# A change to a kernel

A Trainium2 kernel in raw Bass. Each change is traced through the code before it is run; then its result is given, and at the end why.

## The inputs

From the reference program:

~~~python
D_MODEL = 1024
BATCH = 1
SEQ = 256
DEPTH = 1
CHUNK = 64
Q_BLOCK = 128
SB_HEADS = 8
SB_HEAD_DIM = 64
DA_HEADS = 4
DA_HEAD_DIM = 64
SB_WIDTH = SB_HEADS * SB_HEAD_DIM
DA_WIDTH = DA_HEADS * 2 * DA_HEAD_DIM
IN_WIDTH = 3 * SB_WIDTH + 3 * DA_WIDTH
N_BRANCH = 2
ROPE_THETA = 500000.0
ROPE_DIM = DA_HEAD_DIM // 4
D_FF = ((8 * D_MODEL // 3 + 255) // 256) * 256
EPS = 1e-6
NEG_INF = -1e30
DEPTH_2 = 2
N_A = DEPTH_2 // 2
N_B = DEPTH_2 - N_A
RMS_EPS = 1e-6
FOX_HEADS = 16
FOX_HEAD_DIM = D_MODEL // FOX_HEADS
FOX_WIDTH = FOX_HEADS * FOX_HEAD_DIM
MLA_HEADS = 16
MLA_NOPE = 64
MLA_ROPE = 32
MLA_V = 64
KV_RANK = 4 * MLA_V
Q_RANK = 12 * MLA_V
ROPE_THETA_2 = 10000.0
D_FF_2 = ((8 * D_MODEL // 3 + 255) // 256) * 256
_drawn_inputs = setup_inputs
def setup_inputs(seed=0):
    out = dict(first_inputs(seed))
    for name, value in second_inputs(seed + 1).items():
        if name != "x":
            out[name + "_2"] = value
    return out
def setup_inputs(seed=0):
    import zlib
    import numpy as np
    out = dict(_drawn_inputs(seed))
    spreads = {}
    factors = {'g_q': 4.433,
     'g_k': 5.702,
     'lam_q1': 8.0,
     'lam_k2': 2.751,
     'g_sub': 4.644,
     'b_gate': 8.0,
     'g_ffn': 3.568,
     'attn_norm_2': 6.24,
     'ffn_norm_2': 3.477,
     'kv_norm_2': 8.0,
     'ckv_norm_2': 8.0,
     'cq_norm_2': 8.0,
     'final_norm_2': 2.785}
    for name, (base, spread) in spreads.items():
        noise = np.random.default_rng([zlib.crc32(name.encode()), seed]).standard_normal(out[name].shape)
        drawn = base * np.exp(spread * noise) if base else spread * noise
        out[name] = __import__('jax').numpy.asarray(drawn.astype(out[name].dtype))
    for name, factor in factors.items():
        out[name] = (out[name] * factor).astype(out[name].dtype)
    return out
~~~

## The kernel

This version passes the check below. Parts that the changes do not touch are left out, as marked.

~~~python
from contextlib import ExitStack
import numpy as np
import concourse.bass as bass
from concourse import mybir
P = 128
TOK = 256
D = 1024
NC = D // P
DFF = ((8 * D // 3 + 255) // 256) * 256
NG = DFF // 256
SLAB = 1024
SLOTS = 6
# ... lines 13 to 18 stand in the diff
NORMS = 7
LAMBDA_INIT = 0.2
TWO_PI = (6.28125, 0.0019350051879882812, 3.0199157663e-07)
SB, DA, GATE, BRANCH, WOUT, FFN1 = 0, 12, 24, 40, 48, 56
FOX = FFN1 + 6 * NG
FOXO = FOX + 24
FFN2 = FOXO + 8
DQ = FFN2 + 6 * NG
KVA = DQ + 6
G0 = KVA + 3
UK = G0 + 3
UV = UK + 2
GAP = UV + 2
KROPE = KVA + 2
UQ = GAP + 1
MLAO = UQ + 9
FFN3 = MLAO + 8
NSLAB = FFN3 + 6 * NG
V_GAIN = 0
V_BGATE = 64
V_CKV = 80
V_CQ = 82
V_GQ = 88
V_GK = 89
V_GSUB = 90
V_LAM = 91
V_BF = V_LAM + 256
V_WF = V_BF + 16
V_END = V_WF + 128
C_ID = 0
C_ONES = 128
C_PAIR = 256
C_ROT = 384
C_TRI = 512
C_NEG = 640
C_TRIF = 768
C_MCHUNK = 1024
C_MCAUSAL = 1408
C_COS = 1792
C_SIN = 2048
C_COLS = 2304
C_END = 2307
SB_AT = {DA + 3 * c: c for c in range(4)}
# ... lines 62 to 67 left out
def trunk(nc, xT_d, slab_d, vec_d, con_d, pos_d, out_d):
    f32, f32r, i32 = mybir.dt.float32, mybir.dt.float32r, mybir.dt.int32
    ALU, ACT = mybir.AluOpType, mybir.ActivationFunctionType
    with ExitStack() as ctx:
        def sb(name, shape, dt=f32):
            return ctx.enter_context(nc.sbuf_tensor(name, shape, dt))
        def sem(name):
            return ctx.enter_context(nc.semaphore(name))
# ... lines 76 to 80 left out
        a_hi, a_lo = a_pair[:, :, 0:TOK], a_pair[:, :, TOK:2 * TOK]
# ... lines 82 to 89 left out
        sq = sb("sq", [P, 2 * TOK])
# ... lines 91 to 93 left out
        sumsq = sb("sumsq", [P, TOK])
# ... lines 95 to 101 left out
        bank = [ctx.enter_context(nc.psum_tensor(f"bank{i}", [P, 512], f32)) for i in range(8)]
        def span(t, a, n):
            return t[:, a:a + n]
# ... lines 105 to 107 left out
        sb_v = span(arena, 2048, 1024).rearrange("p (t n) -> p t n", t=2)
        da_q, da_k = chunks(arena, 3072, 4), chunks(arena, 4096, 4)
        da_v = span(arena, 5120, 1024).rearrange("p (t n) -> p t n", t=2)
        gates = chunks(arena, 6144, 16)
        fox_q, fox_k = chunks(arena, 0, 8), chunks(arena, 2048, 8)
        fox_v = span(arena, 4096, 2048).rearrange("p (t n) -> p t n", t=2)
        mla_q, mla_k = chunks(arena, 0, 16), chunks(arena, 4096, 16)
        mla_v = span(arena, 8192, 2048).rearrange("p (t n) -> p t n", t=2)
        eps_v = span(arena, 8192, TOK)
        k_rope = span(arena, 3840, TOK)
# ... lines 118 to 122 left out
        sp_hi, sp_lo = (span(arena_r, at, 1024).rearrange("p (e n) -> p e n", e=2) for at in (4096, 5120))
        osq_hi, osq_lo = span(arena_r, 4096, TOK), span(arena_r, 5120, TOK)
        tri = span(arena_r, 6144, 2 * P)
        pick = sb("pick", [P, HEADS], f32r)
        decay = span(arena_r, 6144, 384)
# ... lines 128 to 131 left out
        wf = span(vec, V_WF, 128).rearrange("p (k h) -> p k h", h=HEADS)
        wf_split = sb("wf_split", [P, NC, 32], f32r)
        wf_hi, wf_lo = wf_split[:, :, 0:16], wf_split[:, :, 16:32]
        ident = span(con, C_ID, P)
        ones = span(con, C_ONES, P)
        eps = span(con, C_COLS, 1)
# ... lines 138 to 150 left out
        sum_done, r_ready, col_ready = sem("sum_done"), sem("r_ready"), sem("col_ready")
# ... lines 152 to 187 left out
        sq_made, sq_added, sq_first = sem("sq_made"), sem("sq_added"), sem("sq_first")
# ... lines 189 to 194 left out
        def latent(i):
            if i < 6:
                return span(vec, V_CQ + i, 1), cq_hi[:, i, :], cq_lo[:, i, :]
            return span(vec, V_CKV + i - 6, 1), ckv_hi[:, i - 6, :], ckv_lo[:, i - 6, :]
        def lat_bank(i):
            return half((4, 0, 1, 2)[i % 4], 0)
        def gain(m, c):
            return span(vec, V_GAIN + 8 * m + c, 1)
        def half(b, i):
            return bank[b][:, i * TOK:(i + 1) * TOK]
# ... lines 205 to 211 left out
        def soft_bank(g):
            if g < HEADS:
                return bank[4 if g % 2 else 6]
            k = (g - HEADS) // 2
            if g % 2:
                return bank[3 if 2 * k < MLA_ROWS else 4]
            return bank[6]
# ... lines 219 to 223 left out
        def da_pair(side, j):
            return span(arena, (3072, 4096)[side] + 2 * TOK * j, 2 * TOK)
        PAIR_SUMS = ((1, 0), (0, 0), (1, 1), (0, 1))
        def pair_bank(side, j):
            return bank[(1, 0)[side] if j else 3]
# ... lines 229 to 255 left out
        def add_index(m):
            return 7 * m + (6 if m > 4 else 0)
# ... lines 258 to 340 left out
                sp.dma_start(out_d[:, c:c + count, :], outT[:, c:c + count, :]).then_inc(out_done, 16)
            sp.wait_ge(out_done, 16 * len(OUT_PARTS))
        @block.tensor
        def _(pe):
            def mm(out, lhsT, rhs, start):
                return nc.tensor.matmul(out, lhsT, rhs, start=start, stop=True, skip_group_check=True)
            def by_weights(slot, col, out, x_hi, x_lo, start):
                hi, lo = w_hi[:, slot, col:col + P], w_lo[:, slot, col:col + P]
                mm(out, hi, x_hi, start)
                mm(out, hi, x_lo, False)
                return mm(out, lo, x_hi, False)
            def by_tokens(hi, lo, out, x_hi, x_lo, start):
                mm(out, x_hi, hi, start)
                mm(out, x_lo, hi, False)
                return mm(out, x_hi, lo, False)
            def first_column_slabs(n, outs, m):
                pe.wait_ge(lo_made, n + len(outs))
                def product(i, k, low):
                    slot, w = (n + i) % SLOTS, slice(k * P, k * P + P)
                    if low:
                        return mm(outs[i], w_hi[:, slot, w], a_lo[:, k, :], False)
                    mm(outs[i], w_hi[:, slot, w], a_hi[:, k, :], k == 0)
                    mm(outs[i], w_lo[:, slot, w], a_hi[:, k, :], False)
                for k in range(NC + 1):
                    if k < NC:
                        pe.wait_ge(ahi_ready, 8 * m + k + 1)
                        product(0, k, False)
                    if k:
                        if len(outs) == 2:
                            product(1, k - 1, False)
                        pe.wait_ge(alo_ready, 8 * m + k)
                        last = [product(i, k - 1, True) for i in range(len(outs))]
                for ins in last:
                    ins.then_inc(slab_done, 1)
            def very_first_slabs():
                for i, ks in ((0, range(0, 4)), (0, range(4, 6)), (1, range(0, 4)), (0, range(6, 8)), (1, range(4, 8))):
                    for k in ks:
                        if k == 0:
                            pe.wait_ge(half_lo[i], 1)
                        if k == 4:
                            pe.wait_ge(lo_made, i + 1)
                        pe.wait_ge(alo_ready, k + 1)
# ... lines 383 to 391 stand in the diff
                last.then_inc(slab_done, 1)
            def stacked_slab(n, out, hi, lo):
                pe.wait_ge(lo_made, n + 1)
                for k in range(NC):
                    w = w_hi[:, n % SLOTS, k * P:k * P + P]
                    mm(out, w, hi[:, k, :], k == 0)
                    last = mm(out, w, lo[:, k, :], False)
                last.then_inc(slab_done, 1)
            def row_slab(n, slot, x_hi, x_lo, first, free={}, order=range(NC), between=None):
                pe.wait_ge(lo_made, n + 1)
                for c in order:
                    if c in free:
                        pe.wait_ge(*free[c])
                    if between and c == 2:
                        between()
                    last = by_weights(slot, c * P, acc(c), x_hi, x_lo, first and c % 2 == 0)
                last.then_inc(slab_done, 1)
            def last_rows(n, xs, hi_ready, lo_ready, head=4):
                def ended(c, last):
                    if c in (1, 3, 5):
                        last.then_inc(acc_done, 1)
                s0, s1 = n % SLOTS, (n + 1) % SLOTS
                x_hi, x_lo = xs[1]
                pe.wait_ge(*lo_ready[0])
                pe.wait_ge(lo_made, n + 1)
                for c in range(head):
                    by_weights(s0, c * P, acc(c), *xs[0], False)
                pe.wait_ge(*hi_ready[1])
                pe.wait_ge(lo_made, n + 2)
                for c in range(head):
                    mm(acc(c), w_hi[:, s1, c * P:c * P + P], x_hi, False)
                    mm(acc(c), w_lo[:, s1, c * P:c * P + P], x_hi, False)
                pe.wait_ge(*lo_ready[1])
                for c in range(head):
                    ended(c, mm(acc(c), w_hi[:, s1, c * P:c * P + P], x_lo, False))
                for c in range(head, NC):
                    for j, slot in enumerate((s0, s1)):
                        last = by_weights(slot, c * P, acc(c), *xs[j], False)
                        if c == NC - 1:
                            last.then_inc(slab_done, 1)
# ... lines 432 to 444 stand in the diff
                slot = n % SLOTS
                if c < 4:
                    if J:
                        pe.wait_ge(qk_taken, 4 * J + c - 3)
                    first = J in (0, 4) and c == 0
                    if first and J:
                        first_column_slabs(n, [half(QK_BANK[i], 0) for i in range(2)], m)
                    elif first:
                        very_first_slabs()
                    elif J not in (0, 4) or c != 1:
                        column_slab(n, slot, qk_half(J, c))
                    return
                pe.wait_ge(lo_made, n + 1)
                if J and c == 4:
                    pe.wait_ge(v_taken, J)
                if J == 3 and c == 4:
                    pe.wait_ge(q_factor, 1)
                for k in range(4):
                    w = slice(k * TOK, (k + 1) * TOK)
                    for t in range(2):
                        x = (slice(None), 4 * (c - 4) + k, slice(t * P, t * P + P))
                        last = by_tokens(w_hi[:, slot, w], w_lo[:, slot, w], half(V_BANK, t), a_hi[x], a_lo[x],
                                         c == 4 and k == 0 and t == 0)
                last.then_inc(slab_done, 1)
            def sb_scores(c):
                pe.wait_ge(qk_taken, 8)
                if c:
                    pe.wait_ge(a_exp, 2 * c)
                rows = (slice(0, 64), slice(64, 128))
                for e, r in enumerate(rows):
                    mm(bank[6 + e][:, 0:256], sb_k[r, c, 0:P], sb_q[r, c, :], True)
                for e, r in enumerate(rows):
                    mm(bank[6 + e][:, 256:384], sb_k[r, c, P:TOK], sb_q[r, c, P:TOK], False).then_inc(z_done, 1)
            def sb_between(c):
                if c == 0:
                    pe.wait_ge(tri_made, 1)
                    pe.wait_ge(pad_clear, 2)
                for e in range(2):
                    b = bank[6 + e]
                    pe.wait_ge(sp_low, 2 * c + e + 1)
                    for part in (sp_hi, sp_lo):
                        mm(b[:, 0:384], tri[:, 0:P], part[:, e, 0:384], False)
                    for part in (sp_hi, sp_lo):
# ... lines 488 to 504 left out
            def da_norm_sum(i):
# ... lines 506 to 509 left out
                if side:
                    mm(pair_bank(side, j)[:, :], con[:, C_PAIR:C_PAIR + P], sq[:, :], True).then_inc(pair_sum, 1)
                    return
                pe.wait_ge(k_factor, j + 1)
                for c in range(2):
                    for t in range(2):
                        last = mm(pair_bank(side, j)[:, 4 * c + t:4 * c + t + 3:2], sq[:, c * TOK + t * P:c * TOK + t * P + P],
                                  con[:, C_PAIR:C_PAIR + P:64], True)
                last.then_inc(pair_sum, 1)
            def da_scores(h):
# ... lines 520 to 522 left out
                for e in range(2):
                    r = slice(64 * e, 64 * e + 64)
                    mm(bank[6 + e][:, 0:128], da_q[r, h, 0:P], da_k[r, h, 0:P], True)
                    last = mm(bank[6 + e][:, 128:384], da_q[r, h, P:TOK], da_k[r, h, :], False)
# ... lines 527 to 531 left out
            def da_turn(h):
# ... lines 533 to 535 left out
                turn(soft_p[:, 0, :], bank[0]).then_inc(dt_done, 1)
# ... lines 537 to 573 left out
                pe.wait_ge(s_taken, HEADS + 2 * k)
                for g in (2 * k, 2 * k + 1):
                    for out, of_q, of_k in TILES:
                        last = mm(soft_bank(HEADS + g)[:, out], mla_q[:, g, of_q], mla_k[:, g, of_k], out.start == 0)
                    last.then_inc(s_done, 1)
            def turned(g):
                pe.wait_ge(p_ready, g + 1)
                if g:
                    pe.wait_ge(t_taken, g)
                turn(soft_p[:, g % 2, :], bank[7]).then_inc(t_done, 1)
            def outputs(k):
                if k < 8:
                    pe.wait_ge(v_taken, 4 + k // 2 + 1)
                pe.wait_ge(t_taken, 2 * k + 2)
                if k:
                    pe.wait_ge(o_lo, k)
                pair_values(fox_v if k < 8 else mla_v, k % 8, half(5, 0), o_done)
            def attend(n):
                for at, steps in ((SB_AT, {3: sb_values, 0: sb_scores, 2: sb_between}),
                                  (DA_AT, {0: da_scores, 2: da_turn, 3: da_values, 5: da_out_sum})):
                    for lag, step in steps.items():
                        if n - lag in at:
                            step(at[n - lag])
                if n - 3 in FOX_AT:
                    outputs(FOX_AT[n - 3])
                if n in FOX_AT:
                    fox_scores(FOX_AT[n])
                if n - 1 in FOX_AT:
                    turned(2 * FOX_AT[n - 1])
                if n - 2 in FOX_AT:
                    turned(2 * FOX_AT[n - 2] + 1)
            def mla_attend(n):
                if n == MLA_LAST + 2:
                    outputs(15)
                elif n - 3 in MLA_AT and n != MLA_LAST + 3:
                    if n == 3:
                        pe.wait_ge(uv_taken, 2)
                    outputs(8 + MLA_AT[n - 3])
                if n == MLA_LAST + 1:
                    turned(HEADS + 14)
                elif n - 2 in MLA_AT and n != MLA_LAST + 2:
                    turned(HEADS + 2 * MLA_AT[n - 2])
                if n in MLA_AT:
# ... lines 617 to 625 stand in the diff
                last.then_inc(slab_done, 1)
            def ff(p):
                return ff_hi[:, p, :], ff_lo[:, p, :]
            def ffn_round(f, base, i, last=False):
                n, q = base - 1 + 6 * i, 22 * f + 2 * i
                slot = [(base - 1 + c) % SLOTS for c in range(6)]
                for p in range(2):
                    pe.wait_ge(gu_taken, q + p - 1)
                    wide_slab(n + 3 * p, slot[3 * p], bank[4 + 2 * p])
                    pe.wait_ge(ff_made, q + p - 1)
                    if last and p:
                        column_slab(n + 4, slot[4], half(7, 0))
                    else:
                        wide_slab(n + 3 * p + 1, slot[3 * p + 1], bank[5 + 2 * p])
                    if p == 0:
                        pe.wait_ge(fflo_ready, q)
                        row_slab(n + 2, slot[2], *ff(1), False)
                if last:
                    last_rows(n + 5, [ff(0), ff(1)],
                              *([(done, q + 1), (done, q + 2)] for done in (ffhi_ready, fflo_ready)))
                    return
                pe.wait_ge(fflo_ready, q + 1)
                row_slab(n + 5, slot[5], *ff(0), False)
            def ffn(f, base):
                q = 22 * f
# ... lines 651 to 658 stand in the diff
                row_slab(base + 4, (base + 4) % SLOTS, *ff(0), True)
                with pe.Fori(1, NG - 1) as i:
                    ffn_round(f, base, i)
                ffn_round(f, base, NG - 1, last=True)
            def rows_out(base, xs, hi_ready, lo_ready, free={}, head=4):
                for c in range(NC - 2):
                    pe.wait_ge(*lo_ready(c))
                    row_slab(base + c, (base + c) % SLOTS, *xs(c), c == 0, {} if c else free)
                    attend(base + c)
                for n in range(base + NC - 2, base + NC + 2):
                    attend(n)
                last_rows(base + NC - 2, *([of(NC - 2), of(NC - 1)] for of in (xs, hi_ready, lo_ready)), head)
            pe.wait_ge(warm_ready, 1)
            for _ in range(WARM):
                mm(half(7, 0), soft_t[:, 0, 0:P], soft_t[:, 0, 0:TOK], True)
            for J in range(2):
                for c in range(6):
                    n = SB + 6 * J + c
                    qkv_slab(J, c, n, 0)
                    if n == 4:
                        norm_sum(0)
            for J in range(2, 4):
                for c in range(6):
                    n = DA + 6 * (J - 2) + c
                    qkv_slab(J, c, n, 0)
                    if J == 3 and c in (0, 2):
                        da_norm_sum(c // 2)
                    attend(n)
            for c in range(16):
                n = GATE + c
                if c >= 2:
                    pe.wait_ge(g_taken, c - 1)
                else:
                    pe.wait_ge(qk_taken, 16)
                column_slab(n, n % SLOTS, half(GATE_BANK[c % 2], 0))
                if c < 2:
                    da_norm_sum(2 + c)
                attend(n)
            for s in range(8):
                n, (j, side) = BRANCH + s, branch(s)
                if s == 0:
                    pe.wait_ge(sbo_lo, 4)
                    pe.wait_ge(g_taken, 15)
# ... lines 702 to 706 left out
                    pe.wait_ge(branch_taken, s - 1)
                pe.wait_ge(lo_made, n + 1)
                hi, lo, b = (ob_hi, ob_lo, branch_bank(s)) if side else (oa_hi, oa_lo, branch_bank(s))
                for e in range(2):
                    for k in range(4):
                        last = by_weights(n % SLOTS, k * TOK + e * P, half(b, e), hi[:, k, :], lo[:, k, :], k == 0)
                last.then_inc(slab_done, 1)
                attend(n)
            rows_out(WOUT, lambda c: (b_hi[:, c, :], b_lo[:, c, :]), lambda c: (mhi_ready, c // 2 + 1),
                     lambda c: (mlo_ready, c // 2 + 1), head=2)
            ffn(0, FFN1)
            for J in range(4, 8):
                for c in range(6):
                    n = FOX + 6 * (J - 4) + c
                    qkv_slab(J, c, n, 2)
                    if n == FOX + 1:
                        pe.wait_ge(wf_ready, 1)
                        for k in range(NC):
                            mm(bank[7][0:32, TOK:2 * TOK], wf_split[:, k, :], a_hi[:, k, :], k == 0)
                            last = mm(bank[7][0:32, TOK:2 * TOK], wf_split[:, k, :], a_lo[:, k, :], False)
                        last.then_inc(f_raw, 1)
                    if n == FOX + 2:
                        norm_sum(2)
                    if n == FOX + 4:
                        pe.wait_ge(f_turned, 1)
                        for t in range(2):
                            last = nc.tensor.transpose(bank[7][:, 32 * t:32 * t + 32],
                                                       tmp[0:32, 0, t * P:(t + 1) * P], ident[0:32, 0:32])
                        last.then_inc(f_done, 1)
                    if n == FOX + 5:
                        pe.wait_ge(f_ready, 1)
                        out = bank[7][0:16, 256:512]
                        mm(bank[7][0:16, 128:256], forget[:, 64:80], con[:, C_TRIF:C_TRIF + P], True)
                        mm(out, forget[:, 64:80], con[:, C_TRIF:C_TRIF + TOK], True)
                        mm(out[:, P:TOK], forget[:, 80:96], con[:, C_TRIF:C_TRIF + P], False).then_inc(c_done, 1)
                    attend(n)
            rows_out(FOXO, lambda c: (fo_hi[:, c, :], fo_lo[:, c, :]), lambda c: (o_hi, c + 1),
                     lambda c: (o_lo, c + 1), free={0: (qk_taken, 32), 6: (v_taken, 8)})
            ffn(1, FFN2)
            for i in range(9):
                n = DQ + i
                if i >= 4:
                    pe.wait_ge(latlo_ready, i - 3)
# ... lines 750 to 762 stand in the diff
                    mm(half(7, 0), ones, sumsq[:, :], True).then_inc(latsum_done, 1)
            def keys_slab(e):
                m, banks = UK + e, kv_banks(e)
                if e:
                    pe.wait_ge(rope_ready, 2)
                else:
                    pe.wait_ge(latlo_ready, 8)
                pe.wait_ge(lo_made, m + 1)
                for k in range(2):
                    for c in range(4):
                        last = by_weights(m % SLOTS, 512 * k + P * c, half(banks[c // 2], c % 2),
                                          ckv_hi[:, k, :], ckv_lo[:, k, :], k == 0 and c % 2 == 0)
                last.then_inc(slab_done, 1)
            def values_slab(e):
                m, banks = UV + e - 2, kv_banks(e)
                pe.wait_ge(uk_taken, e - 1)
                if e == 3:
                    pe.wait_ge(uq_nope, 2)
                pe.wait_ge(lo_made, m + 1)
                for k in range(2):
                    for t in range(2):
                        w, x = slice(512 * k, 512 * k + 512), (slice(None), k, slice(t * P, t * P + P))
                        last = by_tokens(w_hi[:, m % SLOTS, w], w_lo[:, m % SLOTS, w],
                                         bank[banks[t]][:, :], ckv_hi[x], ckv_lo[x], k == 0)
                last.then_inc(slab_done, e - 1)
            def uq_step(step):
                n, out, pair = uq_slab(step), uq_bank(step), 2 * int(step[1]) + (step[0] == "B")
                if step == "R0":
                    pe.wait_ge(latlo_ready, 6)
                elif step[0] == "R":
                    pe.wait_ge(uk_taken, 2)
                    pe.wait_ge(uq_rotated, int(step[1]))
                elif pair < 2:
                    pe.wait_ge(ff_made, 22 * 2)
                elif pair < 5:
                    pe.wait_ge(uv_taken, (1, 1, 2)[pair - 2])
                else:
                    pe.wait_ge(uq_nope, 2 * pair - 4)
                pe.wait_ge(lo_made, n + 1)
                for b in range(6):
                    last = by_weights(n % SLOTS, b * P, out, cq_hi[:, b, :], cq_lo[:, b, :], b == 0)
                last.then_inc(slab_done, 1)
            uq_step("R0")
            pe.wait_ge(sq_added, add_index(5))
            pe.wait_ge(latr_ready, 1)
            mm(half(7, 0), ones, sumsq[:, :], True).then_inc(latsum_done, 1)
# ... lines 809 to 818 left out
            for c in range(NC):
                pe.wait_ge(o_lo, 8 + c + 1)
                n, hi, lo = MLAO + c, mo_hi[:, c, :], mo_lo[:, c, :]
                if c == 0:
                    row_slab(n, n % SLOTS, hi, lo, True, {0: (uq_nope, 12), 2: (uq_nope, 14), 4: (uq_nope, 16),
                                                          6: (s_taken, HEADS + 12)}, (0, 1, 2, 3, 6, 7, 4, 5))
                elif c < NC - 1:
                    row_slab(n, n % SLOTS, hi, lo, False,
                             between=(lambda: turned(HEADS + 15)) if MLA_ROWS + c == MLA_LAST + 2 else None)
                else:
                    pe.wait_ge(lo_made, n + 1)
                    for out in range(NC):
                        last = by_weights(n % SLOTS, out * P, acc(out), hi, lo, False)
# ... lines 832 to 837 left out
            for i, pair in enumerate((sumsq[:, :], sq[:, 0:TOK])):
                pe.wait_ge(fin_added, i + 1)
                mm(half(7, 0), ones, pair, i == 0)
            pe.wait_ge(pool_added, 1)
            mm(half(7, 0), ones, sq[:, TOK:2 * TOK], False)
            for c in (6, 7):
                pe.wait_ge(fin_squared, c + 1)
                last = mm(half(7, 0), ones, squared[:, c, :], False)
            last.then_inc(sum_done, 1)
        @block.scalar
        def _(act):
# ... lines 849 to 853 left out
            def split_hi(n, slot, turn):
                act.wait_ge(loaded[slot], 16 * (turn + 1))
                nc.scalar.activation(w_hi[:, slot, :], stage[:, slot, :], ACT.Copy).then_inc(hi_made, 1)
            def next_hi(n):
                m = n + SLOTS
                if m < NSLAB:
                    act.wait_ge(slab_done, n + 1)
                    act.wait_ge(loaded[m % SLOTS], 16 * (m // SLOTS + 1))
                    if m in UQ_STEP:
# ... lines 863 to 866 left out
                        hi, raw = uq_packed(w_hi, step), uq_raw(step)
                    elif m == KROPE:
                        hi, _, raw = rope_parts(m)
                    else:
                        cols = (slice(None), m % SLOTS, slice(0, 8 if m == GAP else SLAB))
                        hi, raw = w_hi[cols], stage[cols]
                    nc.scalar.activation(hi, raw, ACT.Copy).then_inc(hi_made, 1)
            def inverse_rms(out, sums, count):
                chain(nc.scalar.activation(out, sums, ACT.Ln, scale=1.0 / count, bias=eps[0:out.shape[0], :]))
# ... lines 876 to 882 left out
            def square(x, index):
                if index >= 2:
                    act.wait_ge(sq_added, index - 1)
                nc.scalar.activation(sq[:, (index % 2) * TOK:(index % 2 + 1) * TOK], x, ACT.Square
                                     ).then_inc(sq_made, 1)
            def squares(m, chunks_):
                for c in chunks_:
                    if c == 0:
                        nc.scalar.activation(sumsq[:, :], xT[:, c, :], ACT.Square).then_inc(sq_first, 1)
                    else:
                        square(xT[:, c, :], add_index(m) + c - 1)
            def norm_start(m):
                for c in range(NC):
                    act.wait_ge(x_ready, 8 * (m - 1) + c + 1)
                    nc.scalar.activation(a_hi[:, c, :], xT[:, c, :], ACT.Copy, scale=gain(m, c)
                                         ).then_inc(ahi_ready, 1)
                    squares(m, (c,))
            def norm_end(m):
                act.wait_ge(sum_done, m + 1)
# ... lines 902 to 910 left out
            def latent_split(i):
                raw, (g, hi, _) = lat_bank(i), latent(i)
# ... lines 913 to 915 left out
                if i in (0, 6):
                    nc.scalar.activation(sumsq[:, :], raw, ACT.Square).then_inc(sq_first, 1)
                else:
                    square(raw, add_index(5) - 6 + (i - 1 if i < 6 else 5))
                nc.scalar.activation(hi, raw, ACT.Copy, scale=g).then_inc(lathi_ready, 1)
            def sb_log(c):
                for e in range(2):
                    act.wait_ge(z_done, 2 * c + e + 1)
                    t = soft_s[:, e, :]
                    chain(nc.scalar.activation(t, bank[6 + e][:, 0:384], ACT.Abs))
# ... lines 926 to 932 left out
            def sb_exp(c):
                for e in range(2):
                    act.wait_ge(incl_done, 2 * c + e + 1)
                    nc.scalar.activation(soft_t[:, e, :], bank[6 + e][:, 0:384], ACT.Exp).then_inc(a_exp, 1)
# ... lines 937 to 948 left out
            def da_turned(h):
                act.wait_ge(dt_done, h + 1)
                nc.scalar.activation(soft_t[:, h % 2, :], bank[0][:, 0:384], ACT.Copy).then_inc(dt_taken, 1)
# ... lines 952 to 973 left out
            def turned(g):
                act.wait_ge(t_done, g + 1)
                nc.scalar.activation(soft_t[:, g % 2, :], bank[7][:, 0:384], ACT.Copy).then_inc(t_taken, 1)
# ... lines 977 to 1047 left out
            def ffn_round(f, base, i, last=False):
                for c in range(5 if last else 6):
                    n, slot, q, p = base - 1 + 6 * i + c, (base - 1 + c) % SLOTS, 22 * f + 2 * i + c // 3, c // 3
# ... lines 1051 to 1060 left out
                    if not last or n + SLOTS < NSLAB:
                        act.wait_ge(slab_done, n + 1)
                        split_hi(n + SLOTS, slot, i + (base - 1 + c) // SLOTS + 1)
# ... lines 1064 to 1079 left out
            def x_hi(c):
                nc.scalar.activation(a_hi[:, c, :], xT[:, c, :], ACT.Copy, scale=gain(0, c)).then_inc(ahi_ready, 1)
# ... lines 1082 to 1100 left out
            def pair_squares(i):
                side, j = PAIR_SUMS[i]
                act.wait_ge(qk_taken, 16 if j else 12)
                nc.scalar.activation(sq[:, :], da_pair(side, j), ACT.Square).then_inc(pair_sq, 1)
# ... lines 1105 to 1130 left out
            def gates_out(c):
                act.wait_ge(g_taken, c + 2)
                for i in (c, c + 1):
                    nc.scalar.activation(gates[:, i, :], gates[:, i, :], ACT.Sigmoid, bias=span(vec, V_BGATE + i, 1)
# ... lines 1135 to 1163 left out
            for n in range(FOX, FOXO):
# ... lines 1165 to 1172 left out
                if n == FOX + 5:
                    act.wait_ge(c_done, 1)
                    act.wait_ge(pick_ready, 4)
                    for r in (0, 64):
                        last = nc.scalar.activation(decay[r:r + 16, :], bank[7][0:16, 128:512], ACT.Copy)
# ... lines 1178 to 1185 left out
            for i in range(9):
# ... lines 1187 to 1197 left out
                if i == 8:
                    act.wait_ge(slab_done, n + 1)
                    nc.scalar.activation(tmp[64:128, 1, :], lat_bank(i)[0:64, :], ACT.Copy).then_inc(rope_moved, 1)
# ... lines 1201 to 1213 left out
            def values_out(e):
                act.wait_ge(slab_done, UV + e - 1)
                act.wait_ge(latcol_ready, 1)
                for t in range(2):
                    last = nc.scalar.activation(mla_v[:, t, 512 * (e - 2):512 * (e - 1)],
                                                bank[kv_banks(e)[t]][:, :], ACT.Copy, scale=r_col[:, t:t + 1])
# ... lines 1220 to 1264 left out
        def _(dve):
# ... lines 1266 to 1274 left out
            def minus_hi(out, a, hi):
                return nc.vector.tensor_tensor(out, a, hi.bitcast(f32), ALU.subtract)
            def split_lo(n, slot):
                dve.wait_ge(hi_made, n + 1)
                minus_hi(w_lo[:, slot, :], stage[:, slot, :], w_hi[:, slot, :]).then_inc(lo_made, 1)
            def next_lo(n):
                m = n + SLOTS - LAG
                if m < NSLAB:
# ... lines 1283 to 1286 left out
                    elif m == KROPE:
                        hi, low_part, raw = rope_parts(m)
                        parts = low_part, raw, hi
# ... lines 1290 to 1293 left out
            def scaled_lo(out, x, g, hi):
                return nc.vector.scalar_tensor_tensor(out, x, g, hi.bitcast(f32), ALU.mult, ALU.subtract)
# ... lines 1296 to 1303 left out
            def norm_start(m, last_slab):
                def low(c):
                    dve.wait_ge(ahi_ready, 8 * m + c + 1)
                    scaled_lo(a_lo[:, c, :], xT[:, c, :], gain(m, c), a_hi[:, c, :]).then_inc(alo_ready, 1)
# ... lines 1308 to 1335 left out
            def sb_softplus(c):
                for e in range(2):
                    dve.wait_ge(z_log, 2 * c + e + 1)
                    chain(nc.vector.scalar_tensor_tensor(soft_p[:, e, :], bank[6 + e][:, 0:384], 0.0,
# ... lines 1340 to 1354 left out
            def da_max(h):
# ... lines 1356 to 1358 left out
                for e in range(2):
                    for t, cols in enumerate(TILES):
                        last = masked_max(2 * e + t, bank[6 + e], C_MCHUNK, soft_s[:, e, :], cols)
# ... lines 1362 to 1408 left out
            def out_low(k):
                hi, lo = (fo_hi, fo_lo) if k < 8 else (mo_hi, mo_lo)
                dve.wait_ge(o_hi, k + 1)
                minus_hi(lo[:, k % 8, :], half(5, 0), hi[:, k % 8, :]).then_inc(o_lo, 1)
# ... lines 1413 to 1536 left out
            def x_lo(c):
                dve.wait_ge(ahi_ready, c + 1)
                scaled_lo(a_lo[:, c, :], xT[:, c, :], gain(0, c), a_hi[:, c, :]).then_inc(alo_ready, 1)
# ... lines 1540 to 1545 left out
            def lambdas():
                dve.wait_ge(in_vec, 16)
                for e in range(2):
                    q, k = (span(vec, V_LAM + 128 * e + 64 * i, 64) for i in range(2))
# ... lines 1550 to 1553 left out
                nc.vector.tensor_scalar(g_sub, span(vec, V_GSUB, 1), 1.0 - LAMBDA_INIT, None, ALU.mult)
# ... lines 1555 to 1573 left out
            chain(nc.vector.tensor_scalar(g_k, span(vec, V_GK, 1), 0.125, None, ALU.mult))
# ... lines 1575 to 1591 left out
            def rotated(side, j):
# ... lines 1593 to 1595 left out
                else:
                    dve.wait_ge(pair_sq, 2 * j + 2)
                    last = nc.vector.scalar_tensor_tensor(x, x, span(vec, V_GQ, 1), table(C_COS), ALU.mult, ALU.mult)
# ... lines 1599 to 1636 left out
            for s in range(8):
# ... lines 1638 to 1645 left out
                times(gated, bank[branch_bank(s)][:, :].rearrange("p (c t) -> p c t", t=TOK), gated
# ... lines 1647 to 1669 left out
            for n in range(FOX, FOXO):
# ... lines 1671 to 1677 left out
                if n == FOX + 4:
                    dve.wait_ge(f_raw, 1)
                    column(3)
                    times(tmp[0:32, 0, :], bank[7][0:32, TOK:2 * TOK], rB[0:32, :]).then_inc(f_turned, 1)
                if n == FOX + 5:
                    dve.wait_ge(f_done, 1)
                    for part in range(2):
                        for t in range(2):
                            out = forget[:, 16 * t:16 * t + 16]
                            last = nc.vector.tensor_tensor(
                                out, bank[7][:, 32 * t + 16 * part:32 * t + 16 * part + 16],
                                out if part else span(vec, V_BF, 16), ALU.add)
# ... lines 1690 to 1698 left out
                if n == FOX + 5:
                    dve.wait_ge(chi_ready, 1)
                    for a in (0, 64):
                        minus_hi(decay[a + 32:a + 48, :], bank[7][0:16, 128:512], decay[0:16, :]
# ... lines 1703 to 1713 left out
            for i in range(9):
# ... lines 1715 to 1718 left out
                if i == 2:
                    dve.wait_ge(sum_done, 5)
                    nc.vector.tensor_scalar(eps_v, half(7, 0), EPS / D, EPS * EPS, ALU.mult, ALU.add
                                            ).then_inc(epsv_ready, 1)
                for j in {0: (), 1: (0, 1), 8: ()}.get(i, (i,)):
                    g, hi, lo = latent(j)
                    dve.wait_ge(lathi_ready, j + 1)
                    scaled_lo(lo, lat_bank(j), g, hi).then_inc(latlo_ready, 1)
# ... lines 1727 to 1730 left out
                if i == 8:
                    both = tmp[64:128, 1, :]
                    dve.wait_ge(rope_moved, 1)
                    nc.vector.tensor_tensor(both, lat_bank(8)[64:128, :], both, ALU.add).then_inc(rope_summed, 1)
# ... lines 1735 to 1742 left out
            def keys_out(e):
                dve.wait_ge(latr_ready, 2)
                dve.wait_ge(slab_done, UK + e + 1)
                for c in (0, 2):
                    src = bank[kv_banks(e)[c // 2]]
# ... lines 1748 to 1785 left out
            def add_squares(c, out):
                dve.wait_ge(fin_squared, c + 2)
                nc.vector.tensor_tensor(out, squared[:, c, :], squared[:, c + 1, :], ALU.add).then_inc(fin_added, 1)
            for c in range(NC):
                residual(6, c, NSLAB - 1)
                if c == 3:
                    add_squares(0, sumsq[:, :])
                if c == 5:
                    add_squares(2, sq[:, 0:TOK])
# ... lines 1795 to 1801 left out
                times(outT[:, c:c + count, :], gained[:, c:c + count, :],
                      rB[:, :].unsqueeze(1).to_broadcast([P, count, TOK])).then_inc(out_ready, 1)
        @block.gpsimd
        def _(pool):
            def below(t):
                t = t.rearrange("p (b t) -> p b t", b=3)[:, 0:3:2, :]
                return nc.gpsimd.affine_select(out=t, in_=t, compare_op=ALU.is_gt, fill=0.0, base=0,
                                               pattern=[[0, 2], [1, P]], channel_multiplier=-1)
            def add_squares(start, count, first):
                pool.wait_ge(sq_first, first)
                for i in range(start, start + count):
                    pool.wait_ge(sq_made, i + 1)
                    if i:
                        pool.wait_ge(sq_added, i)
                    nc.gpsimd.tensor_tensor(sumsq[:, :], sumsq[:, :], sq[:, (i % 2) * TOK:(i % 2 + 1) * TOK],
                                            ALU.add).then_inc(sq_added, 1)
            nc.gpsimd.memset(soft_t[:, 0, 0:TOK], 0.0).then_inc(warm_ready, 1)
            add_squares(0, 7, 1)
            nc.gpsimd.memset(tmp[:, 0:4, :], 0.0).then_inc(swap_clear, 1)
            nc.gpsimd.memset(g_swapped, 0.0).then_inc(g_clear, 1)
            for part in (sp_hi, sp_lo):
                nc.gpsimd.memset(part[:, :, 384:512].bitcast(f32), 0.0).then_inc(pad_clear, 1)
            for c in range(4):
                for e in range(2):
                    pool.wait_ge(a_exp, 2 * c + e + 1)
                    below(soft_t[:, e, :]).then_inc(a_masked, 1)
            for h in range(4):
                pool.wait_ge(osq_made, h + 1)
                if h == 0:
                    pool.wait_ge(pair_sum, 4)
                nc.gpsimd.tensor_tensor(sq[:, 0:TOK], o_raw[:, h % 2, :], o_raw[:, h % 2, :], ALU.mult).then_inc(osq_full, 1)
                pool.wait_ge(osq_full, h + 1)
                pool.wait_ge(do_taken, h + 1)
                nc.gpsimd.tensor_tensor(osq_lo, sq[:, 0:TOK], osq_hi.bitcast(f32), ALU.subtract).then_inc(osq_low, 1)
            for m in range(1, 5):
                add_squares(add_index(m), 7, m + 1)
                if m == 1:
                    pool.wait_ge(slab_done, WOUT + NC)
                    nc.gpsimd.memset(decay[:, :].bitcast(f32), 0.0)
                    nc.gpsimd.memset(pick[:, :].bitcast(f32), 0.0).then_inc(pick_clear, 1)
                    pool.wait_ge(pick_clear, 1)
                    for a in range(0, P, 32):
                        nc.gpsimd.tensor_copy(pick[a:a + 16, :], ident[a:a + 16, a:a + 16]).then_inc(pick_ready, 1)
# ... lines 1845 to 1851 stand in the diff
    con = np.zeros((P, C_END), np.float32)
    p, f = np.arange(P)[:, None], np.arange(P)[None, :]
    con[:, C_ID:C_ID + P] = p == f
    con[:, C_ONES:C_ONES + P] = 1
    con[:, C_PAIR:C_PAIR + P] = p // 64 == f // 64
    half = ROPE_DIM // 2
    for m in range(P):
        if m % 64 < half:
            con[m + half, C_ROT + m] = -1
        elif m % 64 < ROPE_DIM:
            con[m - half, C_ROT + m] = 1
    con[:, C_TRI:C_TRI + P] = -1.0 * (p >= f)
    con[:, C_NEG:C_NEG + P] = -1
    con[:, C_TRIF:C_TRIF + P] = -8.0 * (p <= f)
    con[:, C_TRIF + P:C_TRIF + TOK] = -8
    for at, seen in ((C_MCHUNK, f // 64 <= p // 64), (C_MCAUSAL, f <= p)):
        for b in (0, 2):
            con[:, at + b * P:at + (b + 1) * P] = np.where(seen, 0, -1e30)
    inv = np.float32(500000.0) ** (-np.arange(0, ROPE_DIM, 2, dtype=np.float32) / np.float32(ROPE_DIM))
    ang = (np.arange(TOK, dtype=np.float32)[None, :] * inv[:, None]).astype(np.float32)
    con[:, C_COS:C_COS + TOK] = 1
    for m in range(P):
        if m % 64 < ROPE_DIM:
            con[m, C_COS:C_COS + TOK] = np.cos(ang[m % half])
            con[m, C_SIN:C_SIN + TOK] = np.sin(ang[m % half])
    con[:, C_COLS] = EPS
    inv = np.float32(10000.0) ** (-np.arange(0, 16, dtype=np.float32) * np.float32(2.0) / np.float32(32))
    con[64:, C_COLS + 1] = np.tile(inv, 4)
    con[64:, C_COLS + 2] = np.repeat([1, 1, -1, 1], 16)
    return con
def _slabs(a):
    def blocks(w, k, n):
        return w.reshape(k, P, n).transpose(1, 0, 2).reshape(P, k * n)
    def cols(w, n0):
        return blocks(w[:, n0:n0 + P], 8, P)
    def qkv(w, at, width, j):
        q, k, v = at + 256 * j, at + width + 256 * j, at + 2 * width + 256 * j
        yield from (cols(w, q), cols(w, q + P), cols(w, k), cols(w, k + P))
        yield from (blocks(w[512 * e:512 * e + 512, v:v + 256], 4, 256) for e in range(2))
    def rows(w):
        return [w[P * c:P * c + P] for c in range(NC)]
    def ffn(gate, up, down):
        for i in range(NG):
# ... lines 1895 to 1953 left out
~~~

## The check

Each version is built for the chip and then run in the instruction-level simulator with its race detector on. The run must end, and the outputs must be finite and agree with the reference within bounds. A version can fail by a data race, a semaphore race, a deadlock, NaN or inf, wrong values, a read of memory that it has not written, or a refusal by the build. The simulator fills memory that was never written with NaN and refuses most reads of bytes that still belong to an earlier tile.

## Change 1, to the kernel above

~~~diff
--- before.py
+++ after.py
@@ -13,6 +13,7 @@
 LAG = 2
 HALF = SLAB // 2
 WARM = 6
+SUM_AT = 2
 EPS = 1e-6
 ROPE_DIM = 16
 HEADS = 16
@@ -383,9 +384,11 @@
                         last = by_weights(i, k * P, half(QK_BANK[i], 0), a_hi[:, k, :], a_lo[:, k, :], k == 0)
                     if ks[-1] == 7:
                         last.then_inc(slab_done, 1)
-            def column_slab(n, slot, out, hi=a_hi, lo=a_lo, kv=False):
+            def column_slab(n, slot, out, hi=a_hi, lo=a_lo, kv=False, sums=None):
                 pe.wait_ge(lo_made, n + 1)
                 for k in range(NC):
+                    if sums and k == SUM_AT:
+                        norm_sum(sums)
                     if kv:
                         pe.wait_ge(blo_ready, k + 1)
                     last = by_weights(slot, k * P, out, hi[:, k, :], lo[:, k, :], k == 0)
@@ -432,13 +435,6 @@
                     ended(c, last)
             def norm_sum(m):
                 pe.wait_ge(in_con, 16)
-                if m == 5:
-                    last = add_index(m) + 6
-                    pe.wait_ge(sq_added, last)
-                    mm(half(7, 0), ones, sumsq[:, :], True)
-                    pe.wait_ge(sq_made, last + 1)
-                    mm(half(7, 0), ones, span(sq, last % 2 * TOK, TOK), False).then_inc(sum_done, 1)
-                    return
                 pe.wait_ge(sq_added, add_index(m) + 7)
                 mm(half(7, 0), ones, sumsq[:, :], True).then_inc(sum_done, 1)
             def qkv_slab(J, c, n, m):
@@ -617,9 +613,11 @@
                     mla_scores(MLA_AT[n])
                 if n - 2 in MLA_AT and n != MLA_LAST + 2:
                     turned(HEADS + 2 * MLA_AT[n - 2] + 1)
-            def wide_slab(n, slot, out):
+            def wide_slab(n, slot, out, sums=None):
                 pe.wait_ge(lo_made, n + 1)
                 for k in range(NC):
+                    if sums and k == SUM_AT:
+                        norm_sum(sums)
                     w = slice(k * P, k * P + P)
                     mm(out[:, :], w_hi[:, slot, w], a_pair[:, k, :], k == 0)
                     last = mm(out[:, 0:TOK], w_lo[:, slot, w], a_hi[:, k, :], False)
@@ -651,8 +649,9 @@
                 if f:
                     pe.wait_ge(ff_made, q)
                 first_column_slabs(base, [half(4, 0), half(5, 0)], 2 * f + 1)
-                norm_sum(2 * f + 1)
-                wide_slab(base + 2, (base + 2) % SLOTS, bank[6])
+                if f == 0:
+                    norm_sum(1)
+                wide_slab(base + 2, (base + 2) % SLOTS, bank[6], 2 * f + 1 if f else None)
                 pe.wait_ge(r_ready, 2 * f + 2)
                 wide_slab(base + 3, (base + 3) % SLOTS, bank[7])
                 pe.wait_ge(fflo_ready, q + 1)
@@ -750,13 +749,11 @@
                 if i == 0:
                     first_column_slabs(n, [lat_bank(0), lat_bank(1)], 4)
                 elif 2 <= i < 6:
-                    column_slab(n, n % SLOTS, lat_bank(i))
+                    column_slab(n, n % SLOTS, lat_bank(i), sums=4 if i == 2 else None)
                 elif i == 8:
                     stacked_slab(n, lat_bank(i), b_hi, b_lo)
                 elif i >= 6:
                     column_slab(n, n % SLOTS, lat_bank(i), b_hi, b_lo, kv=i == 6)
-                if i == 1:
-                    norm_sum(4)
                 if i == 6:
                     pe.wait_ge(sq_added, add_index(5) - 1)
                     pe.wait_ge(epsv_ready, 1)
@@ -1845,7 +1842,7 @@
                         pool.wait_ge(pick_ready, a // 32 + 1)
             add_squares(add_index(5) - 6, 5, 6)
             add_squares(add_index(5) - 1, 1, 7)
-            add_squares(add_index(5), 6, 8)
+            add_squares(add_index(5), 7, 8)
             pool.wait_ge(fin_squared, 6)
             nc.gpsimd.tensor_tensor(sq[:, TOK:2 * TOK], squared[:, 4, :], squared[:, 5, :], ALU.add).then_inc(pool_added, 1)
 def _constants():
~~~

### Trace

1. Hunks in order.
 - `SUM_AT = 2` is new.
 - `column_slab` gains `sums`, calling `norm_sum(sums)` before its k=2 product.
 - `norm_sum` loses its m=5 branch (waits on `sq_added` and `sq_made`, reads of `sumsq` and half of `sq`, bank 7).
 - `wide_slab` gains `sums` in the same way.
 - `ffn` keeps the early `norm_sum(1)` for f=0, and passes 3 or 5 into the slab at base+2 (bank 6) for f=1 and f=2.
 - The DQ loop moves `norm_sum(4)` from after i=1 into the i=2 slab.
 - Pool's last `add_squares` goes from 6 additions to 7.

2. Names and arguments. `norm_sum` is defined after `column_slab`, in the same enclosing function. The body looks it up when called, and all calls come later, so it is bound. The values passed are 3, 4, 5 or None; `if sums and k == SUM_AT` is true for each number at k=2 only. Value 0 would be dropped, but `norm_sum(0)` is still called directly in the J loop. Each m is therefore summed once: 0 and 2 directly, 1 directly, 3 and 5 in `wide_slab`, 4 in `column_slab`. The call `ffn(2, ...)` lies in the omitted lines 832-837; the old m=5 branch implies it.

3. Counts for m=5. `add_index(5)` = 35+6 = 41. ACT squares chunk 0 into `sumsq` with `sq_first`, and chunks 1 to 7 take indices 41 to 47. Pool now runs i=41..47.
 - i=41 waits `sq_made` 42 and `sq_added` 41, giving 42.
 - i=44 waits `sq_made` 45, giving 45.
 - i=47 waits `sq_made` 48 and `sq_added` 47, giving 48.
 PE waits `sq_added` for 41+7 = 48. This is exactly reachable, and no printed wait asks for 49. Would the new addition read the right half of `sq`? Index 47 is odd in both `square` and Pool, so both use columns 256:512. The sum holds chunk 0 plus seven, all eight. The old form had six additions plus a second matmul, so the value is the same up to rounding.

4. Counts before it. Latents run from 41-6 = 35: Pool takes 35..39 with `sq_first` 6, then 40 with `sq_first` 7, and finally `sq_first` 8. ACT's first squares are five for m=0..4, two latent and one for m=5, giving 8. For m=4 the indices are 28..34, and `norm_sum(4)` waits 35, which latent additions need not supply. No count is shifted.

5. Does ACT's ring in `sq` still hold? Index 47 waits `sq_added` 46, so Pool has finished index 45 in the same half before the overwrite. PE no longer reads this half. At the end Pool writes `sq[:, TOK:2 * TOK]` after its own read at i=47, with `fin_squared` 6 awaited. DVE writes `sumsq` only after `residual(6, 0..3)`, and that takes the finished last FFN rows. Those follow PE's matmul through `sum_done` and `r_ready`, because `wide_slab(base + 3)` waits `r_ready`. That closes both buffers.

6. Bank bits in `wide_slab`. For f=1, k=0 starts bank 6 and k=1 adds. Then `mm(half(7, 0), ones, sumsq, True)` starts bank 7, and k=2..7 add to bank 6. By the Trainium skill's PSUM page, a starting matmul clears bits only in its own 2 KiB bank, so bank 6's partial sum survives. In the DQ case i=2, `lat_bank(2)` is `half(1, 0)`, bank 1; it too is separate from bank 7.

7. Is bank 6 free earlier than before? Its first two chunks now precede the `sq_added` wait. `first_column_slabs` has already waited for `alo_ready` 8m+8, meaning all eight chunks of the new x are split. Those chunks come from residuals over the finished output rows, and these consumed every attention output. Bank 6 scores were read before the probabilities were turned and used, so their readers are done. `ff_made` q covers the previous FFN. The same argument frees bank 1 for `lat_bank(2)`: it held `acc` columns (definition left out) consumed by that residual. Closed without the square count.

8. Bank 7 around the moved sum. After `wide_slab(base+2)`, PE waits `r_ready` 2f+2 before writing bank 7 again. In DQ, slabs i=2..5 use banks 1, 2, 4, 0, and the sum at i=6 is preceded by `epsv_ready`, DVE's read of `half(7, 0)` after `sum_done` 5. PE writes bank 7 later than before, never earlier, relative to its prior readers.

9. Could the new position deadlock? The new precondition for the sum is `lo_made` base+3, or DQ+3 in DQ. With LAG=2, the low part of DQ+2 comes from `next_lo(DQ-2)`; m = n+4. Its high part comes from stepping slab DQ-4, already finished before the last rows complete. DVE's wait for `sum_done` 5 stands at i=2; by then DQ-2 and later calls lie behind it, provided the usual order in the omitted lines. For FFN base the same: base+2 comes from base-2, while DVE's dependence on the sum starts with `r_ready`. The body of `norm_start(m, last_slab)` past its `low` helper is not printed, so the exact placement of base-2's low split is unseen. Nothing printed puts it behind the sum.

10. ACT side of the same question. ACT may wait in `norm_end` for `sum_done` m+1. The high part of base+2 needs only `slab_done` base-3, before this norm. Squares need Pool's additions only, and Pool waits nothing from PE inside `add_squares` for m=3, 4 or 5. No cycle appears.

11. Could ACT overwrite `sumsq` while the delayed sum reads it? `latent_split(0)` writes it, with waits in omitted lines 913-915. `slab_done` for DQ and DQ+1 was already signalled before the old `norm_sum(4)`, so those counts alone did not protect the old read. A guard by `sum_done` is unaffected. A guard by the slab i=2 completion still follows, since the sum at k=2 is issued before the k=7 increment and matmuls complete in program order, as the Trainium skill's TensorE page states. The sum's operand is complete: 35 additions are awaited.

12. New operands. Pool's addition is SBUF only, the same shape as its six predecessors. The fp32 `ones` matmul is the old one. f32r and fp32 matmuls already alternate on PE; each loads its own weights, so the interleaving does not lose the stationary operand.

13. Weighing. Counts for m=5 agree at 48, banks stay apart and the orderings close. The riskiest new access is the delayed read of `sumsq` for m=4, beside ACT's latent square; the completion order before DQ+2's `slab_done`, or `sum_done` 5, covers it. A smaller doubt is the unprinted placement of low splits around the norm. The forecast is a pass.

Verdict before the run: it passes the check (chance of passing: 86 in 100).

### Result

The version passed the check. It also gave the right result on a Trainium2 chip.

## Why change 1 passed

A near version deadlocked:

~~~text
DeadlockException: Deadlock detected!
simulate(): machine quiescent with 39 timeline(s) still parked — deadlock:
  core 0 I-5284: parked on SemWait { wait: SyncWait { sync_type: semaphore, id: 235, ant_name: Some("sq_added"), wait_mode: sem_ge_imm, wait_value: Some(48), wait_reg: None }, receive_overhead_ns: 29 }
  core 0 I-7074: parked on SemWait { wait: SyncWait { sync_type: semaphore, id: 128, ant_name: Some("sum_done"), wait_mode: sem_ge_imm, wait_value: Some(6), wait_reg: None }, receive_overhead_ns: 8 }
~~~

From that version to this one:

~~~diff
--- before.py
+++ after.py
@@ -1843,5 +1843,5 @@
             add_squares(add_index(5) - 6, 5, 6)
             add_squares(add_index(5) - 1, 1, 7)
-            add_squares(add_index(5), 6, 8)
+            add_squares(add_index(5), 7, 8)
             pool.wait_ge(fin_squared, 6)
             nc.gpsimd.tensor_tensor(sq[:, TOK:2 * TOK], squared[:, 4, :], squared[:, 5, :], ALU.add).then_inc(pool_added, 1)
~~~

The count on `sq_added` for m=5 is where this could most easily break. The removed branch of `norm_sum` waited for `add_index(m) + 6` = 47 additions, then summed the eighth square straight from `sq`. Now every m runs `pe.wait_ge(sq_added, add_index(m) + 7)`, and `wide_slab` asks for 41 + 7 = 48. `add_squares(add_index(5), 7, 8)` adds indices 41 to 47, and index 47 raises the count to 48. `sumsq` then holds chunk 0 plus seven squares.

The near version kept a count of 6. Pool ended at index 46, so the count stopped at 47. That matches I-5284, parked on `sq_added` 48, likely the wait in `norm_sum(5)`. The sixth `sum_done` never came, and I-7074 is parked on it, likely in the m=5 normalisation. The message names no engine.

The rule comes from the code: a wait is met only if the increments reach its value. Moving the sum between k=1 and k=2 is safe for the open group because the sum starts in bank 7 while the group is in bank 6 or bank 1. By the Trainium skill's PSUM page, a starting matmul clears bits only in its own bank. The race detector found nothing in this order, and the version was also right on a chip.

The trace in hindsight. The forecast was right. Step 3 decided it: seven additions from 41 reach 48, the value awaited.

Step 5 is false in "PE no longer reads this half": the ending still has `mm(half(7, 0), ones, sq[:, TOK:2 * TOK], False)`, after `pool_added`. Step 10 is false in "needs only `slab_done` base-3": `next_hi` also waits on `loaded`. Its "Squares need Pool's additions only" is false too: `norm_start` waits on `x_ready` first. None of these changes the finding.

Steps 2, 7, 9 and 11 rested partly on left-out lines. The run shows no deadlock from the low splits of step 9 and no race on `sumsq` from step 11; which left-out wait guards that read stays unseen.

To carry over. When a special case is folded into a common wait, recount the producer's loop for that case: its last increment must reach the new wait value, and its last addition must complete the sum that is read.
